# A change to a kernel

A Trainium2 kernel in raw Bass. Each change is traced through the code before it is run; then its result is given, and at the end why.

## The inputs

From the reference program:

~~~python
D_MODEL = 1024
BATCH = 1
SEQ = 512
DEPTH = 1
DEC_BATCH = 8
DEC_SEQ = 16
PAST_LEN = 512
CHUNK = 64
N_MEM = 256
EPS = 1e-6
GDN_HEADS = 4
GDN_DK = 128
GDN_DV = 128
GDN_CONV = 4
GDN_QK = GDN_HEADS * GDN_DK
GDN_V = GDN_HEADS * GDN_DV
GDN_CONV_DIM = 2 * GDN_QK + GDN_V
SC_DIM = 256
SC_GROUPS = 4
SC_CONV = 3
SB_HEADS = 4
SB_DH = 64
SB_W = SB_HEADS * SB_DH
SB_BLOCK = 128
D_MIX = GDN_V + SC_DIM + SB_W
IN_SIZES = (GDN_QK, GDN_QK, GDN_V, GDN_V, GDN_HEADS, GDN_HEADS,
            SC_DIM, SC_DIM, SC_DIM, SB_W, SB_W, SB_W)
D_IN = 2 * GDN_QK + 2 * GDN_V + 2 * GDN_HEADS + 3 * SC_DIM + 3 * SB_W
MEM_HEADS = 4
MEM_DH = 128
MEM_W = MEM_HEADS * MEM_DH
D_FF = 2816
FFN_CONV = 3
kernel_name = "hybrid_streaming_encoder_step"
F32 = jnp.float32
~~~

The reference program's inputs, by name, type and shape:

~~~text
x_prompt: float32 [1, 512, 1024]
x_sample: float32 [8, 16, 1024]
mem_prompt: float32 [1, 256, 1024]
state_gdn: float32 [1, 8, 4, 128, 128]
cache_gdn_conv: float32 [1, 8, 3, 1536]
cache_sc_conv: float32 [1, 8, 2, 256]
cache_sb_k: float32 [1, 8, 512, 4, 64]
cache_sb_v: float32 [1, 8, 512, 4, 64]
cache_mem_k: float32 [1, 8, 256, 4, 128]
cache_mem_v: float32 [1, 8, 256, 4, 128]
cache_ffn_conv: float32 [1, 8, 2, 2816]
norm_mix_g: float32 [1, 1024]
w_in: float32 [1, 1024, 3592]
gdn_conv_w: float32 [1, 4, 1536]
gdn_A_log: float32 [1, 4]
gdn_dt_bias: float32 [1, 4]
gdn_norm_g: float32 [1, 128]
sc_conv_w: float32 [1, 3, 256]
sc_norm_g: float32 [1, 256]
sb_norm_g: float32 [1, 256]
w_mix_out: float32 [1, 1024, 1024]
norm_mem_g: float32 [1, 1024]
mem_in_norm_g: float32 [1, 1024]
w_mq: float32 [1, 1024, 512]
w_mk: float32 [1, 1024, 512]
w_mv: float32 [1, 1024, 512]
mq_norm_g: float32 [1, 128]
mk_norm_g: float32 [1, 128]
w_mo: float32 [1, 512, 1024]
norm_ffn_g: float32 [1, 1024]
w_gate: float32 [1, 1024, 2816]
w_up: float32 [1, 1024, 2816]
ffn_conv_w: float32 [1, 3, 2816]
w_down: float32 [1, 2816, 1024]
~~~

## The kernel

This version passes the check below. Parts that the changes do not touch are left out, as marked.

~~~python
import concourse.bass as bass
from concourse import mybir
from contextlib import ExitStack
import math
F32 = mybir.dt.float32
F32R = mybir.dt.float32r
ALU = mybir.AluOpType
ACT = mybir.ActivationFunctionType
AX = mybir.AxisListType
P = 128
D_MODEL, SEQ, DEC_BATCH, DEC_SEQ, PAST_LEN = 1024, 512, 8, 16, 512
KD = D_MODEL // P
TOK = SEQ + DEC_BATCH * DEC_SEQ
PT = SEQ // P
NT = TOK // P
HALF = TOK // 2
N_MEM, EPS = 256, 1e-6
HEADS, DK = 4, 128
# ... lines 19 to 31 left out
BLOCK = 64
# ... lines 33 to 43 left out
EARLY = 1152
# ... lines 45 to 54 left out
DEEP = 4
# ... lines 56 to 61 left out
def hybrid_step(nc, A, O):
    ctx = ExitStack()
    with ctx:
# ... lines 65 to 83 left out
        att_a = [at(f"att_a{n}", [P, 640], R0 + 5152 * n) for n in range(DEEP)]
        att_m = [at(f"att_m{n}", [P, 648], R0 + 5152 * n + 2560 if n < 3 else MEMV) for n in range(DEEP)]
        att_t = [t[:, 0:640] for t in att_m]
# ... lines 87 to 99 left out
        XTb = [at(f"XTb{n}", [P, HEADS, BLOCK], R0 + TILE * (1, 1, 3, 3, 5)[n] + BT * (n % 2)) for n in range(NT)]
        Xb = [at(f"Xb{n}", [P, HEADS, BLOCK], MEMV - 4096 + BT * n if n < PT else R0 + TILE * 5 + BT) for n in range(NT)]
        lmb = [at(f"lmb{n}", [P, HEADS, BLOCK], MEMV + BT * n if n < PT else CQ + BT * (n - PT)) for n in range(LM_RING)]
# ... lines 103 to 116 left out
        sumrow = at("sumrow", [P, TOK], EARLY + 4 * 2560)
# ... lines 118 to 127 left out
        cq_odd = [at(f"cq_odd{n}", [P, SEQ], o) for n, o in enumerate((R0 + 18016, R3 + 38912))]
# ... lines 129 to 145 left out
        probs = [at(f"probs{n}", [P, HEADS, N_MEM], R3 + 30720 + 4096 * n) for n in range(2)]
        probT = [at(f"probT{n}", [P, HEADS, 2, P], R3 + 38912 + 4096 * n) for n in range(2)]
# ... lines 148 to 155 left out
        shi = [at(f"shi{n}", [P, half_block, HALF], o, F32R) for n, o in enumerate(S_HI)]
        u1, u2, u3 = [at(f"u{n + 1}", [P, HALF], R5 + 3328 + 15360 + HALF * 4 * n) for n in range(3)]
        v1, v2, v3 = [at(f"v{n + 1}", [P, HALF], (RF + 3 * TILE, R0 + 12288, R0 + 13568)[n]) for n in range(3)]
        lead_hi, lead_lo = [at(f"lead_{n}", [P, LEAD, TOK], R0 + LEAD * TOK * 4 * i, F32R) for i, n in enumerate(("hi", "lo"))]
        first_hi, first_lo = [at(f"first_{n}", [P, FIRST, TOK], EARLY + FIRST * TOK * 4 * i, F32R) for i, n in enumerate(("hi", "lo"))]
# ... lines 161 to 169 left out
        LTb = [at(f"LTb{n}", [P, HEADS, BLOCK], at_cb + BT * n) for n in range(NT)]
# ... lines 171 to 174 left out
        ident = keep("ident", [P, P])
# ... lines 176 to 186 left out
        S_LO.append(at_r5[0])
        slo = [at(f"slo{n}", [P, half_block, HALF], o, F32R) for n, o in enumerate(S_LO)]
        sraw = [at(f"sraw{n}", [P, half_block, HALF], o) for n, o in enumerate(S_LO)]
        xq = {(0, 0): at("xq11", [P, half_block, HALF], RF), (0, 1): at("xq12", [P, half_block, HALF], at_ones),
              (1, 0): at("xq21", [P, half_block, HALF], R3 + 51200), (1, 1): at("xq22", [P, half_block, HALF], R3 + 46080)}
        bident = keep("bident", [P, BLOCK])
# ... lines 193 to 230 left out
        bank = [ctx.enter_context(nc.psum_tensor(f"bank{b}", [P, 512], F32)) for b in range(8)]
        bank_full = [sem(f"bank_full{b}") for b in range(8)]
        bank_free = [sem(f"bank_free{b}") for b in range(8)]
        w_loaded = [sem(f"w_loaded{n}") for n in range(3)]
        s = {n: sem(n) for n in (
            "eps_ready", "ident_ready", "consts", "small_loaded", "gains_loaded", "w_first", "w_first_lo", *[f"x_loaded{n}" for n in range(X_PARTS)], "ones_ready", "xhi_ready", "xlo_ready", "sqx_ready", "sqs_ready", "rx_ready",
            "hf_ready", "hhi_ready", "hlo_ready", "mrow_loaded", "memT_loaded", "mem_hi", "mem_lo", "mk_rstd", "pz_ready", "rstd_ready", "xn_ready", "h_hi_ready",
# ... lines 238 to 244 left out
            "quarters", "s_raw", "s_hi", "s_lo", *[f"t{n}_{k}" for n in ("raw", "hi", "lo") for k in ("gate", "up")],
            "rows_kept", "rows_back", "tap_ready", "out_y", "dve_chain", "act_chain", "pool_chain")}
        def flat(t):
# ... lines 248 to 253 stand in the diff
            return t.rearrange("p a (b c t) -> p a b c t", b=DEC_BATCH // 2, c=2)[:, :, :, n, :]
        def act_slots(n):
            if n < LEAD:
# ... lines 257 to 261 left out
        def half64(g):
            return slice(BLOCK * g, BLOCK * g + BLOCK)
        def packed(b):
            return bank[b][:, 0:HEADS * BLOCK].rearrange("p (a b) -> p a b", a=HEADS)
        def tri(i):
# ... lines 267 to 274 stand in the diff
        ring_at = {name: 0 for name in rings}
        ring = ["main"]
        ksteps = [0]
        ends = {}
        def filled(eng, key):
            b, n = use[key]
            eng.wait_ge(bank_full[b], n)
            return b
        def evacuated(eng, key):
            b, n = use[key]
            eng.wait_ge(bank_free[b], n)
# ... lines 286 to 289 left out
        def is_sample(n):
            return SB_ITEMS[n][0] == "s"
# ... lines 292 to 294 left out
        def passed(eng, key):
            kind, what = ends[key]
# ... lines 297 to 309 left out
        def cols(w, c0, n=256):
            blocks.append((w[:, c0:c0 + n].rearrange("(k p) c -> p k c", p=P), KD, n))
            return len(blocks) - 1
        def rows(w, k0, nk, c0):
            blocks.append((w[k0 * P:(k0 + nk) * P, c0:c0 + 512].rearrange("(k p) c -> p k c", p=P), nk, 512))
# ... lines 315 to 337 left out
        SB_ITEMS = [("p", h, i) for i in range(PT) for h in (0, 1)] + [("s", p, None) for p in range(4)] \
# ... lines 339 to 341 left out
        UNITS = [(name, i, c, h) for name, i in [("sC", B_SC), ("sx", B_SX)] + [(("qkv", n), b) for n, b in enumerate(B_QKV)]
# ... lines 343 to 345 left out
        EVENT_AT = {FIRST_EVENT + e * (len(UNITS) - 1 - FIRST_EVENT) // (EVENTS - 1): e for e in range(EVENTS)}
        assert len(EVENT_AT) == EVENTS
        SQUARE_AT = {u: c for c, u in enumerate((21, 22, 23, 24, 25, 26, 27, 28))}
        SUMS_AT = 29
        FILL = [(("z", n), b, c, h) for n, b in enumerate(B_Z) for c in range(2) for h in range(2)] \
            + [("sB", B_SB, c, h) for c in range(2) for h in range(2)]
        LM_ORDER = [(l, i) if i < PT else (l - 1, i) for l in range(1, LEVELS - 1)
                    for i in (range(NT) if 1 < l <= SAMPLE_LEVELS else range(PT))]
        LAG = 2
# ... lines 355 to 357 left out
        def _(pe):
            T = nc.tensor
            def take(key, long=False, at=None):
                at = "long" if long else at or ring[0]
                b = rings[at][ring_at[at] % len(rings[at])]
                ring_at[at] += 1
                turns[b] += 1
                use[key] = (b, turns[b])
                if turns[b] > 1:
                    pe.wait_ge(bank_free[b], turns[b] - 1)
                return b
            def done(ins, key):
                ins.then_inc(bank_full[use[key][0]], 1)
            def step(ins, key):
                ins.then_inc(s["kstep"], 1)
                ksteps[0] += 1
                ends[key] = ("k", ksteps[0])
            def across(name, i, hi, lo, cs=(0, 1), ready=lambda c, k: None):
                lo_cut(pe, i)
                wh, wl = wv(whi, i), wv(wlo, i)
                for c in cs:
                    keys = [(name, c, h) for h in range(2)]
                    bs = [take(k) for k in keys]
                    for k in range(KD):
                        ready(c, k)
                        for w, parts in ((wh, (hi, lo)), (wl, (hi,))):
                            for h in range(2):
                                for a in parts:
                                    ins = T.matmul(bank[bs[h]][:, 0:HALF], w[:, k, c * P:(c + 1) * P],
                                                   a[:, k, h * HALF:(h + 1) * HALF],
                                                   start=(k == 0 and w is wh and a is hi),
# ... lines 389 to 407 left out
            def unit(name, i, c, h, at="bulk", ks=range(KD)):
# ... lines 409 to 412 left out
                o = bank[take((name, c, h), at=at) if ks[0] == 0 else use[name, c, h][0]][:, 0:HALF]
# ... lines 414 to 432 left out
            def down(name, half, blks, left, tiles, ready=None, behind=lambda i: None, cut=lo_cut):
                keys = [(name, half, t) for t in range(tiles)]
# ... lines 435 to 437 left out
                for i in blks:
                    cut(pe, i)
                    wh, wl = wv(whi, i), wv(wlo, i)
                    for kk in range(blocks[i][1]):
                        if ready:
                            ready(half, k)
                        hi, lo = left(half, k)
                        for t in range(tiles):
                            o = bank[bs[t]][:, :]
                            T.matmul(o, hi[:, t * P:(t + 1) * P], wh[:, kk, :], start=(k == 0), stop=False)
                            T.matmul(o, hi[:, t * P:(t + 1) * P], wl[:, kk, :], start=False, stop=False)
                            ins = T.matmul(o, lo[:, t * P:(t + 1) * P], wh[:, kk, :], start=False, stop=(k == nk - 1))
# ... lines 450 to 458 left out
            def rows_tiles(name, half, blks, left, ts):
# ... lines 460 to 462 left out
                for i in blks:
# ... lines 464 to 466 left out
                    for b, t in zip(bs, ts):
                        tt = slice(t * P, (t + 1) * P)
                        for kk in range(blocks[i][1]):
                            hi, lo = left(half, k + kk)
                            T.matmul(bank[b][:, :], hi[:, tt], wh[:, kk, :], start=(k + kk == 0), stop=False)
                            T.matmul(bank[b][:, :], hi[:, tt], wl[:, kk, :], start=False, stop=False)
                            ins = T.matmul(bank[b][:, :], lo[:, tt], wh[:, kk, :], start=False, stop=(k + kk == nk - 1))
                        if i == blks[-1]:
                            done(ins, (name, half, t))
                    k += blocks[i][1]
                    if ts[-1] == NT - 1:
                        if k < nk:
# ... lines 479 to 492 stand in the diff
                    hp, h2 = divmod(x, 2)
                    b = take(("z", n, 0))
                    w = (i + 1) * P
                    q = cq_odd[hp][:, i * P:(i + 1) * P] if h2 else cq[:, hp, i * P:(i + 1) * P]
# ... lines 497 to 501 left out
                for b2 in range(2):
                    bt = 2 * x + b2
                    pe.wait_ge(s[f"k_cache_loaded{bt}"], 16)
                    for hp in range(2):
                        g = 2 * b2 + hp
                        r = slice(32 * g, 32 * g + 32)
                        last = T.matmul(bank[zo][r, :], qbl[:, hp, bt, :], kTs[bt][:, hp, :], start=True, stop=True)
                        if g == 3:
                            done(last, ("z", n, 0))
                        last = T.matmul(bank[zn][r, 0:P], qbl[:, hp, bt, :], kT[:, hp, SEQ:TOK], start=True, stop=True)
                        if g == 3:
                            done(last, ("z", n, 1))
            def turn_probs(n):
                kind, x, i = SB_ITEMS[n]
# ... lines 516 to 531 stand in the diff
                    for h2, n in enumerate((n0, n1)):
                        x = 2 * hp + h2
                        ins = T.matmul(bank[oc[hp]][64 * h2:64 * h2 + 64, i * P:(i + 1) * P],
                                       ckv[:, j, 256 + 64 * x:320 + 64 * x], att_t[n % DEEP][:, j * P:(j + 1) * P],
# ... lines 536 to 542 left out
            def values(n):
                kind, x, i = SB_ITEMS[n]
# ... lines 545 to 548 left out
                for g in range(2):
                    evacuated(pe, ("AT", n, g))
                a = att_t[n % DEEP]
# ... lines 552 to 562 left out
            def turn_values(n):
                x = SB_ITEMS[n][1]
# ... lines 565 to 567 left out
                ins = T.transpose(bank[oc[2]][:, x * P:(x + 1) * P], ovs[x % 2][:, :], ident[:, :])
# ... lines 569 to 576 left out
            def ready_x(h, k):
# ... lines 578 to 589 left out
                if k == 7:
# ... lines 591 to 593 left out
                    for t in range(NT):
                        ins = T.transpose(bank[b][:, 8 * t:8 * t + 8], rx[0:8, t * P:(t + 1) * P], ident[0:8, 0:8])
# ... lines 596 to 619 left out
            def turn_keys():
                for t in range(NT):
                    evacuated(pe, ("ck", 0, t))
                for hp in range(2):
                    for g, ts in enumerate(((0, 1, 2, 3), (4,))):
                        b = take(("kT", hp, g))
                        for j, t in enumerate(ts):
                            ins = T.transpose(bank[b][:, j * P:(j + 1) * P], ckv[:, t, hp * P:(hp + 1) * P], ident[:, :])
                        done(ins, ("kT", hp, g))
            def square_sums():
                pe.wait_ge(s["consts"], 1)
                bs = [take(("l2", h)) for h in range(2)]
                for part in range(2):
                    pe.wait_ge(s["sq_ready"], 4 * part + 4)
                    for h in range(2):
# ... lines 635 to 637 left out
                        if part == 1:
                            done(ins, ("l2", h))
            def norm_columns():
                for h in range(2):
                    evacuated(pe, ("l2", h))
                b = take(("norms", 0), long=True)
                for t in range(NT):
                    ins = T.matmul(bank[b][:, 8 * t:8 * t + 8], sumrow[:, t * P:(t + 1) * P],
                                   ident[:, :].rearrange("p (g r) -> p g r", r=32)[:, :, 0:2], start=True, stop=True)
                done(ins, ("norms", 0))
            ring[0] = "woven"
            for u, (name, i, c, h) in enumerate(UNITS):
# ... lines 650 to 653 left out
                if u == SUMS_AT:
                    square_sums()
                if u == SUMS_AT + 1:
# ... lines 657 to 663 left out
                scored, turned, valued, back = items_at(EVENT_AT[u])
                if turned is not None:
                    turn_probs(turned)
# ... lines 667 to 710 left out
            def level_products(n):
# ... lines 712 to 717 left out
                if n >= LAG:
                    l2, i2 = LM_ORDER[n - LAG]
                    evacuated(pe, ("Y", l2, i2))
                    dx = packed(take(("dX", l2, i2)))
                for h in range(HEADS):
                    if y is not None:
                        for g in range(2):
                            last_y = T.matmul(y[half64(1 - g), h, :], lmb[n % LM_RING][half64(g), h, :],
                                              Xb[i][half64(g), h, :], start=True, stop=True)
                        if h == HEADS - 1:
                            done(last_y, ("Y", l, i))
                    if dx is not None:
                        for g in range(2):
                            last_dx = T.matmul(dx[half64(g), h, :], Xb[i2][half64(g), h, :], XTb[i2][half64(g), h, :],
                                               start=True, stop=True)
                        if h == HEADS - 1:
                            done(last_dx, ("dX", l2, i2))
            def turn_vk(i):
                tt = slice(i * P, (i + 1) * P)
                for name, f0 in (("Vt", 8), ("Kt", 4)):
                    b = take((name, i))
                    for h in range(HEADS):
                        ins = T.transpose(bank[b][:, h * P:(h + 1) * P], qkvz[:, f0 + h, tt], ident[:, :])
# ... lines 741 to 747 left out
            upper, lower = half64(0), half64(1)
            for i in range(PT):
                evacuated(pe, ("dX", LEVELS - 2, i))
                b = take(("X", LEVELS - 2, i))
                for h in range(HEADS):
                    ins = T.transpose(packed(b)[upper, h, :], XT[i][upper, h, upper], ident[upper, upper])
# ... lines 754 to 809 left out
            def turn_sample_out():
                evacuated(pe, ("o", PT))
                b = take(("oT", 0))
                for h in range(HEADS):
                    ins = T.transpose(bank[b][:, h * P:(h + 1) * P], smp_o[:, h, :], ident[:, :])
# ... lines 815 to 880 left out
            for n in range(2, NT):
                rows_tiles("out", 1, B_OUT[1], left_y, (n,))
                for t in ((0, 1) if n == 2 else (n - 1,)):
                    turn_rows("norm2", t, xn2[t % 2], t + 1)
# ... lines 885 to 900 left out
                    step(ins, blks[0])
                else:
                    ends[blks[1]] = ("bank", (name, 0, 1))
            mk_banks = [take(("mk", 0, t)) for t in range(2)]
# ... lines 905 to 914 stand in the diff
                evacuated(pe, ("mk", 0, t))
                b = take(("memkT", t))
                for h in range(HEADS):
                    ins = T.transpose(bank[b][:, h * P:(h + 1) * P], mkout[:, t, h * P:(h + 1) * P], ident[:, :])
# ... lines 919 to 932 left out
            def query_columns():
# ... lines 934 to 936 left out
                for t in range(NT):
                    ins = T.matmul(bank[b][:, HEADS * t:HEADS * t + HEADS], qrow[:, t * P:(t + 1) * P],
                                   ident[:, :].rearrange("p (g r) -> p g r", r=32)[:, :, 0], start=True, stop=True)
# ... lines 940 to 944 left out
            def mem_scores(i):
                for g in range(2):
                    b = take(("ms", i, g))
                    for j in range(2):
                        h = 2 * g + j
                        ins = T.matmul(bank[b][:, j * N_MEM:(j + 1) * N_MEM], qm[:, h, i * P:(i + 1) * P], memkT[:, h, :],
                                       start=True, stop=True)
# ... lines 952 to 964 stand in the diff
                        evacuated(pe, ("mv", 0, t))
                for g in range(2):
                    evacuated(pe, ("pT", i, g))
                b = take(("om", i))
                for h in range(HEADS):
                    for nb in range(2):
                        ins = T.matmul(bank[b][:, h * P:(h + 1) * P], memv[:, nb, h * P:(h + 1) * P],
                                       probT[i % 2][:, h, nb, :], start=(nb == 0), stop=(nb == 1))
# ... lines 973 to 987 left out
            def sample_values():
                for g in range(2):
                    evacuated(pe, ("pT", PT, g))
                b = take(("oms", 0))
                for h in range(HEADS):
                    for nb in range(2):
                        for b2 in range(2):
                            for p in range(DEC_BATCH // 2):
                                bt, r = 2 * p + b2, slice(32 * p, 32 * p + 32)
                                if h == 0 and nb == 0:
                                    pe.wait_ge(s[f"v_cache_loaded{bt}"], 32)
                                ins = T.matmul(bank[b][r, h * P:(h + 1) * P], pz[b2][:, h, nb, r],
                                               mkraw[bt][:, nb, h * P:(h + 1) * P], start=(nb + b2 == 0), stop=(nb + b2 == 2))
                done(ins, ("oms", 0))
            def turn_sample_values():
                evacuated(pe, ("oms", 0))
                b = take(("om", PT))
                for h in range(HEADS):
                    ins = T.transpose(bank[b][:, h * P:(h + 1) * P], oms[:, h, :], ident[:, :])
# ... lines 1007 to 1048 left out
            def seven(kind, j):
# ... lines 1050 to 1052 left out
                def product(key, w, a):
                    o = bank[take(key)][:, 0:HALF]
# ... lines 1055 to 1058 left out
                    done(ins, key)
# ... lines 1060 to 1076 left out
                use[name, 1, 1] = use[name, 1, 0] if kind == "up" else use[name, "p5"]
# ... lines 1078 to 1091 left out
        def _(sp):
# ... lines 1093 to 1212 left out
            for half in range(2):
                for t in range(NT):
                    evacuated(sp, ("dn", half, t))
                    c = slice(512 * half, 512 * half + 512)
                    dst = O["y_prompt"][t * P:(t + 1) * P, c] if t < PT else O["y_sample"][:, c]
                    D(dst, xres[:, t, c]).then_inc(s["out_y"], 16)
# ... lines 1219 to 1222 left out
        def _(pool):
# ... lines 1224 to 1233 left out
            link(G.memset(ident[:, :], 0.0))
            sel(out=ident[:, :], in_=ident[:, :], compare_op=ALU.not_equal, fill=1.0, base=0, pattern=[[-1, P]],
                channel_multiplier=1).then_inc(s["ident_ready"], 1)
            def cut_lo(i):
                pool.wait_ge(s["w_hi_ready"], i + 1)
                G.tensor_tensor(wv(wlo, i), wv(wraw, i), wv(whi, i).bitcast(F32), ALU.subtract)\
# ... lines 1240 to 1242 left out
            link(G.tensor_tensor(add4[:, :], ident[:, 0:8], ident[:, 32:40], ALU.add))
            link(G.tensor_tensor(add4[:, :], add4[:, :], ident[:, 64:72], ALU.add))
            G.tensor_tensor(add4[:, :], add4[:, :], ident[:, 96:104], ALU.add).then_inc(s["add4_ready"], 1)
# ... lines 1246 to 1278 left out
            G.tensor_copy(lmask[:, 0, :], ident[:, :])
# ... lines 1280 to 1287 left out
            for l in range(LEVELS):
                up = lmask[:, l + 1, :] if l < LEVELS - 1 else uptri[:, :]
                link(G.tensor_tensor(lmask[:, l, :], up, lmask[:, l, :], ALU.subtract))
            link(G.tensor_copy(lmask[lower, 0:LEVELS - 1, upper], lmask[lower, 0:LEVELS - 1, lower]))
            link(G.tensor_copy(bident[upper, :], ident[upper, upper]))
            link(G.tensor_copy(bident[lower, :], ident[lower, lower]))
            link(G.tensor_tensor(newi[:, 0:P], same16[:, :], up16[:, :], ALU.subtract))
# ... lines 1295 to 1300 left out
            for n in past:
                evacuated(pool, ("z", n, 0))
                for t, v in ((att_a, 0.0), (att_m, 1.0)):
                    own = t[n % DEEP][:, 512:640]
# ... lines 1305 to 1312 left out
            def level_mask(n):
# ... lines 1314 to 1316 left out
                G.tensor_tensor(lmb[n % LM_RING][:, :, :], LTb[i][:, :, :], spread(lmask[:, l, upper], 1, [P, HEADS, BLOCK]),
                                ALU.mult).then_inc(s["lm_ready"], 1)
            def beta_source(i):
                if i >= 2:
                    filled(pool, ("brow", i - 2))
                G.tensor_tensor(rsrc[i % 2][1][:, :, :], spread(ident[:, :], 1, [P, HEADS, P]),
# ... lines 1323 to 1328 left out
            for i in range(NT):
# ... lines 1330 to 1336 left out
                link(G.tensor_tensor(XTb[i][:, :, :], LTb[i][:, :, :], spread(lmask[:, 0, upper], 1, [P, HEADS, BLOCK]), ALU.mult))
                G.tensor_tensor(XTb[i][:, :, :], spread(bident[:, :], 1, [P, HEADS, BLOCK]), XTb[i][:, :, :], ALU.subtract)\
# ... lines 1339 to 1360 left out
            for n, f in enumerate(GN):
# ... lines 1362 to 1364 left out
                G.tensor_tensor(mxlo[:, f, :], mixed(f), mxhi[:, f, :].bitcast(F32), ALU.subtract)\
# ... lines 1366 to 1376 left out
            def weight_sums(kind, j):
# ... lines 1378 to 1381 left out
                G.tensor_tensor(t[:, 0], corner(w, 0, 1), corner(w, 0, 0), ALU.subtract)
                G.tensor_tensor(corner(w, 0, 1), corner(w, 1, 1), corner(w, 0, 1), ALU.subtract).then_inc(s["traw_" + kind], 1)
                pool.wait_ge(s["traw_" + kind], 2 * seventh(kind, j) - 1)
                link(G.tensor_tensor(t[:, 1], corner(w, 1, 1), t[:, 0], ALU.subtract))
                G.tensor_tensor(t[:, 2], corner(w, 1, 0), t[:, 1], ALU.subtract).then_inc(s["traw_" + kind], 1)
# ... lines 1387 to 1391 left out
        def _(act_e):
# ... lines 1393 to 1411 left out
                    V(thi[kind][:, :, :, :], traw[kind][:, :, :, :], ACT.Copy).then_inc(s["thi_" + kind], 1)
            def rstd(col, n=1, width=D_MODEL, sem="rstd_ready"):
                link(V(stat[:, 1, col:col + n], stat[:, 0, col:col + n], ACT.Ln, bias=epsc[:, :], scale=1.0 / width))
                V(stat[:, 2, col:col + n], stat[:, 1, col:col + n], ACT.Exp, scale=-0.5).then_inc(s[sem], 1)
# ... lines 1416 to 1422 stand in the diff
            e.wait_ge(s["gains_loaded"], 16)
            def token_hi(p):
                e.wait_ge(s[f"x_loaded{p}"], 16)
                for k in (2 * p, 2 * p + 1):
# ... lines 1427 to 1467 left out
            def conv_half(ct, key, h):
                t = cb[ct % 2]
                b = filled(e, key)
# ... lines 1471 to 1482 left out
                e.wait_ge(s["silu_done"], c + 1)
                V(sqA[c][:, :], qkvz[:, c, :], ACT.Square).then_inc(s["sq_ready"], 1)
            scale = SB_DH ** -0.5
            def sb_in(n):
# ... lines 1487 to 1493 stand in the diff
                        passed(e, ("av", n - DEEP))
                for g, (c0, c1) in enumerate(((640 - w, 640),) if kind == "p" else ((0, 512), (512, 640))):
                    b = filled(e, ("z", n, g))
                    z = bank[b][:, 0:c1 - c0]
                    V(att_a[n % DEEP][:, c0:c1], z, ACT.Sigmoid, scale=scale)
# ... lines 1499 to 1508 stand in the diff
            def to_sbuf(dst, keys):
                for h in range(2):
                    to_sbuf_half(dst, keys[h], h)
            cut_hi(B_SC)
# ... lines 1513 to 1525 left out
            def keys_out():
                for hp in range(2):
                    for g, (c0, w) in enumerate(((0, SEQ), (SEQ, P))):
# ... lines 1529 to 1533 left out
            def samples_to_yc():
                b = filled(e, ("oc", 2))
                for h2 in range(2):
                    r = slice(64 * h2, 64 * h2 + 64)
                    for hp in range(2):
                        src = bank[b][r, :].rearrange("p (b a q t) -> p b a q t", b=DEC_BATCH, a=2, q=2)[:, :, hp, h2, :]
                        ins = V(yc[r, hp, SEQ:TOK].rearrange("p (b t) -> p b t", b=DEC_BATCH), src, ACT.Copy)
                ins.then_inc(bank_free[b], 1)
            def values_out(n):
                x = SB_ITEMS[n][1]
                if x >= 2:
                    passed(e, ("av", n - 2))
                b = filled(e, ("ov", n))
                V(ovs[x % 2][:, :], bank[b][:, 0:P], ACT.Copy).then_inc(bank_free[b], 1)
            for u, (name, i, c, h) in enumerate(UNITS):
                if c == 0 and h == 0:
# ... lines 1550 to 1555 stand in the diff
                    values_out(valued)
                if name == "sC":
                    to_sbuf_half(scC[:, c, :], key, h)
                elif name != "sx":
# ... lines 1560 to 1563 left out
                    conv_half(ct, key, h)
# ... lines 1565 to 1570 left out
                    to_yc(0)
                if back == N_S + 3:
                    samples_to_yc()
                if h == 1 and ct >= 1:
# ... lines 1575 to 1582 stand in the diff
            to_yc(1)
            e.preload_act_table_set(LN_EXP)
            def decay_source(i):
                if i >= 2:
# ... lines 1587 to 1589 left out
                for h in range(HEADS):
                    ins = V(qdiag[i % 2][:, h, :], ident[:, :], ACT.Copy, scale=lnr[:, i, h, 0:1])
# ... lines 1592 to 1609 left out
            def blocks_out(i):
                e.wait_ge(s["lt_ready"], i + 1)
                for g in range(2):
                    ins = V(LTb[i][half64(g), :, :], LT[i][half64(g), :, half64(g)], ACT.Copy)
                ins.then_inc(s["lb_ready"], 1)
            for i in range(NT):
# ... lines 1616 to 1628 left out
                V(scr[6 + i % 2][:, :, :], quad(b), ACT.Exp).then_inc(bank_free[b], 1)
# ... lines 1630 to 1637 left out
            for n, (l, i) in enumerate(LM_ORDER):
# ... lines 1639 to 1641 left out
                for g in range(2):
                    ins = V(Xb[i][half64(g), :, :], packed(b)[half64(1 - g), :, :], ACT.Copy)
# ... lines 1644 to 1648 left out
            upper, lower = half64(0), half64(1)
# ... lines 1650 to 1659 left out
            def w_part(i):
                b = filled(e, ("wT", i))
                if i < PT:
                    ins = V(scr[6 + i % 2][:, :, :], quad(b), ACT.Copy, scale=-1.0)
                else:
                    for n in range(2):
                        ins = V(apart(apart_w[:, n, :, :], n), apart(quad(b), n), ACT.Copy, scale=-1.0)
                ins.then_inc(bank_free[b], 1)
            def vn_part(i):
                b = filled(e, ("vn", i))
                V((smp_vn if i == PT else scr[8 + i % 2])[:, :, :], quad(b), ACT.Copy).then_inc(bank_free[b], 1)
            def o_part(i):
                b = filled(e, ("o", i) if i < PT else ("oT", 0))
                V(qkvz[:, 0:HEADS, i * P:(i + 1) * P], quad(b), ACT.Copy).then_inc(bank_free[b], 1)
# ... lines 1674 to 1688 left out
            for i in range(PT):
# ... lines 1690 to 1696 left out
                elif i == 1:
                    b = filled(e, ("o", PT))
                    V(smp_o[:, :, :], quad(b), ACT.Copy).then_inc(bank_free[b], 1)
# ... lines 1700 to 1722 left out
            for n in range(NT):
# ... lines 1724 to 1727 left out
                if n >= 1:
                    norm_hi("norm2", n - 1)
            cut_hi(B_MQ[0])
            norm_hi("norm2", PT)
# ... lines 1732 to 1748 left out
            for t in range(2):
                b = filled(e, ("memkT", t))
                V(memkT[:, :, t * P:(t + 1) * P], quad(b), ACT.Copy).then_inc(bank_free[b], 1)
            query_out(3)
            to_sbuf(qrow, [("mqn", g) for g in range(2)])
# ... lines 1754 to 1760 left out
            def soft(i):
                e.wait_ge(s["max_ready"], i + 1)
                if i >= 2:
                    filled(e, ("pT", i - 2, 1))
                for h in range(HEADS):
                    b = filled(e, ("ms", i, h // 2)) if h % 2 == 0 else b
                    ins = V(probs[i % 2][:, h, :], bank[b][:, (h % 2) * N_MEM:(h % 2 + 1) * N_MEM], ACT.Exp,
                            bias=mstat[:, 1, i, h:h + 1], scale=qscale[:, 0, i, h:h + 1], accum_out=mstat[:, 2, i, h:h + 1])
                    if h % 2:
                        ins.then_inc(bank_free[b], 1)
            def prob_turned(i):
                if i >= 2:
# ... lines 1773 to 1779 stand in the diff
                V(omhi[:, :, i * P:(i + 1) * P], quad(b), ACT.Copy).then_inc(s["om_hi"], 1)
            def sample_probs_turned():
                e.wait_ge(s["pz_ready"], 1)
                for g in range(2):
                    b = filled(e, ("pT", PT, g))
                    for n in range(2):
                        ins = V(apart(pz[n][:, 2 * g:2 * g + 2, :, :].rearrange("p h n t -> p (h n) t"), n), apart(quad(b), n), ACT.Copy)
# ... lines 1787 to 1806 left out
            V(oms[:, :, :], quad(b), ACT.Copy).then_inc(bank_free[b], 1)
# ... lines 1808 to 1890 left out
        def _(dve):
# ... lines 1892 to 1897 left out
            def cut_lo(i):
# ... lines 1899 to 1902 left out
                V.tensor_tensor(wv(wlo, i), wv(wraw, i), wv(whi, i).bitcast(F32), ALU.subtract)\
                    .then_inc(s["w_lo_dve"], 1)
            for t in cb:
                V.memset(t[:, 0:PAD], 0.0)
            def lo_part(kind, n, hi, lo):
                for g in range(2):
# ... lines 1909 to 1915 stand in the diff
                V.scalar_tensor_tensor(out=xT[:, k, :], in0=xT[:, k, :], scalar=gains[:, 0, k:k + 1], in1=rx[:, :],
                                       op0=ALU.mult, op1=ALU.mult).then_inc(s["hf_ready"], 1)
            def hidden_lo(k):
                dve.wait_ge(s["hhi_ready"], k + 1)
                V.tensor_tensor(hlo[:, k, :], xT[:, k, :], hhi[:, k, :].bitcast(F32), ALU.subtract).then_inc(s["hlo_ready"], 1)
            def token_lo(k):
                dve.wait_ge(s["xhi_ready"], k + 1)
                V.scalar_tensor_tensor(out=xlo[:, k, :], in0=xT[:, k, :], scalar=gains[:, 0, k:k + 1],
                                       in1=xhi[:, k, :].bitcast(F32), op0=ALU.mult, op1=ALU.subtract).then_inc(s["xlo_ready"], 1)
# ... lines 1925 to 1936 left out
            V.tensor_tensor(wlo[0][:, 0:first], wraw[0][:, 0:first], whi[0][:, 0:first].bitcast(F32), ALU.subtract)\
# ... lines 1938 to 1942 left out
            V.tensor_tensor(wlo[0][:, first:BLK], wraw[0][:, first:BLK], whi[0][:, first:BLK].bitcast(F32), ALU.subtract)\
# ... lines 1944 to 2035 left out
            def weights(n):
                kind, x, i = SB_ITEMS[n]
# ... lines 2038 to 2043 left out
                a, m = att_a[n % DEEP], att_m[n % DEEP]
# ... lines 2045 to 2064 left out
            def log_norms():
                evacuated(dve, ("norms", 0))
                link(V.tensor_tensor(ratio[:, :, :], lnr[:, :, :, 1], lnr[:, :, :, 0], ALU.subtract))
# ... lines 2068 to 2072 left out
            for u, (name, i, c, h) in enumerate(UNITS):
# ... lines 2074 to 2123 left out
            for i in range(NT):
# ... lines 2125 to 2132 left out
                V.tensor_tensor(qkD[i][:, :, :], quad(b), d, ALU.mult).then_inc(bank_free[b], 1)
                b = filled(dve, ("kk", i))
                V.tensor_tensor(LT[i][:, :, :], quad(b), d, ALU.mult).then_inc(bank_free[b], 1)
# ... lines 2136 to 2139 left out
                V.tensor_tensor(LT[i][:, :, :], LT[i][:, :, :], quad(b), ALU.mult).then_inc(bank_free[b], 1)
# ... lines 2141 to 2159 left out
            for n, (l, i) in enumerate(LM_ORDER):
# ... lines 2161 to 2167 left out
                if l < last_level(i):
                    V.tensor_tensor(XTb[i][:, :, :], XTb[i][:, :, :], packed(b), ALU.subtract).then_inc(bank_free[b], 1)
# ... lines 2170 to 2181 left out
            for i in range(PT):
                b = filled(dve, ("dX", LEVELS - 1, i))
                V.tensor_copy(XT[i][half64(0), :, half64(1)], packed(b)[half64(0), :, :]).then_inc(bank_free[b], 1)
# ... lines 2185 to 2211 left out
            for i in range(PT):
                b = filled(dve, ("dS", i))
                if i == 0:
                    V.tensor_copy(stP[0][:, :, :], quad(b)).then_inc(bank_free[b], 1)
# ... lines 2216 to 2246 left out
            def scaled_rows(kind, n, base, g, xn):
                evacuated(dve, ({"norm2": "out", "norm3": "mo"}[kind], 1, n))
                dve.wait_ge(s["rstd_ready"], {"norm2": 1, "norm3": 1 + NT}[kind] + n)
# ... lines 2250 to 2308 left out
            def om_part(i):
# ... lines 2310 to 2312 left out
                V.tensor_tensor(omlo[:, :, c], quad(b), omhi[:, :, c].bitcast(F32), ALU.subtract).then_inc(bank_free[b], 1)
# ... lines 2314 to 2369 left out
            def act_lo(n):
                half, k = divmod(n, FT)
                dve.wait_ge(s["ahi_ready"], n + 1)
                hi, lo = act_slots(n)
                V.tensor_tensor(lo, act[:, k, :], hi.bitcast(F32), ALU.subtract).then_inc(s["alo_ready"], 1)
            def token_sums():
# ... lines 2376 to 2388 left out
                V.tensor_tensor(raw[3], x(0, 1), raw[1], ALU.subtract).then_inc(s["s_raw"], 4)
# ... lines 2390 to 2394 left out
            def weight_sums(kind, j):
# ... lines 2396 to 2402 left out
                V.tensor_tensor(corner(w, 0, 1), corner(w, 1, 1), corner(w, 0, 1), ALU.subtract).then_inc(s["traw_" + kind], 1)
                dve.wait_ge(s["traw_" + kind], 2 * seventh(kind, j) - 1)
                link(V.tensor_tensor(t[:, 1], corner(w, 1, 1), t[:, 0], ALU.subtract))
                V.tensor_tensor(t[:, 2], corner(w, 1, 0), t[:, 1], ALU.subtract).then_inc(s["traw_" + kind], 1)
# ... lines 2407 to 2550 left out
def kernel(**inputs):
# ... lines 2552 to 2561 left out
    for name, shape, _ in _OUTS:
        O[name] = nc.dram_tensor(f"out_{name}", shape, F32, kind="ExternalOutput").ap()
# ... lines 2564 to 2571 left out
~~~

## The check

Each version is built for the chip and then run in the instruction-level simulator with its race detector on. The run must end, and the outputs must be finite and agree with the reference within bounds. A version can fail by a data race, a semaphore race, a deadlock, NaN or inf, wrong values, a read of memory that it has not written, or a refusal by the build. The simulator fills memory that was never written with NaN and refuses most reads of bytes that still belong to an earlier tile. The race detector takes semaphore waits and drains, with what follows from them, as order. Queue order serves between TensorE's matmuls and transposes, except in the row-tile case below; on another engine it does not order a compute instruction's write after an earlier compute instruction's read, whatever the distance. It also counts as data races, when nothing orders them, two engines on one PSUM bank and 32-partition quadrant, reads included; two matmuls from different row tiles of one tiling mode into one bank and quadrant; and two Pool instructions in which different Q7 cores both read or both write the same 16 partitions, the cores being counted from each operand's start partition. A wait on an engine's compute instruction covers its earlier compute instructions. Most reads of SBUF or PSUM bytes last written under another tensor's name are refused, padding included.

## Change 1, to the kernel above

~~~diff
--- before.py
+++ after.py
@@ -248,6 +248,8 @@
             return t[:, :, :].rearrange("p a b -> p (a b)")
         def quad(b):
             return bank[b][:, :].rearrange("p (a b) -> p a b", a=4)
+        def eighths(b):
+            return bank[b][:, :].rearrange("p (a b) -> p a b", a=8)
         def conv_s(t):
             return t[:, PAD + SEQ:PAD + SEQ + DEC_BATCH * (PAD + DEC_SEQ)].rearrange("p (b t) -> p b t", b=DEC_BATCH)
         def apart(t, n):
@@ -267,8 +269,6 @@
             return uptri if i < PT else up16
         def mixed(f):
             return qkvz[:, f, :] if f < 4 else yb[:, f - 4, :] if f < 6 else yc[:, f - 6, :]
-        def at_banks(n):
-            return 1 if SB_ITEMS[n][0] == "p" else 2
         turns = [0] * 8
         use = {}
         rings = {"all": tuple(range(8)), "main": (0, 1, 2, 3, 4, 5), "long": (6, 7), "bulk": (0, 1, 2), "woven": (3, 4, 5), "few": (0, 1), "cq": (5, 7, 0, 1), "out": (0, 1, 2, 3, 4), "sums": (5, 6, 7), "tail": (5, 6, 7, 0, 1, 2, 3, 4), "gdn": (2, 3, 4, 5, 6, 7)}
@@ -479,14 +479,22 @@
                             step(ins, i)
                         else:
                             ends[i] = ("bank", (name, half, NT - 1))
+            def turn_quarters(outs, srcs):
+                for j, src in enumerate(srcs):
+                    last = []
+                    for g in range(2):
+                        for c in range(2):
+                            ins = T.matmul(bank[use[outs[g]][0]][half64(c), BLOCK * j:BLOCK * j + BLOCK],
+                                           src[half64(g), half64(c)], ident[half64(g), half64(g)], start=True, stop=True)
+                        last.append(ins)
+                for ins, key in zip(last, outs):
+                    done(ins, key)
             def turn_rows(kind, n, src, ready):
                 pe.wait_ge(s["xn_ready"], ready)
-                for g in range(2):
-                    b = take((kind, n, g))
-                    for j in range(4):
-                        ins = T.transpose(bank[b][:, j * P:(j + 1) * P], src[:, (4 * g + j) * P:(4 * g + j + 1) * P],
-                                          ident[:, :])
-                    done(ins, (kind, n, g))
+                outs = [(kind, n, g) for g in range(2)]
+                for key in outs:
+                    take(key)
+                turn_quarters(outs, [src[:, k * P:(k + 1) * P] for k in range(KD)])
             def scores(n):
                 kind, x, i = SB_ITEMS[n]
                 if kind == "p":
@@ -516,16 +524,15 @@
                 pe.wait_ge(s["A_ready"], n + 1)
                 nb = i + 1 if kind == "p" else 5
                 lo = 640 - nb * P
-                for g in range((nb + 3) // 4):
-                    b = take(("AT", n, g))
-                    for j in range(4 * g, min(nb, 4 * g + 4)):
-                        ins = T.transpose(bank[b][:, (j % 4) * P:(j % 4 + 1) * P],
-                                          att_a[n % DEEP][:, lo + j * P:lo + (j + 1) * P], ident[:, :])
-                    done(ins, ("AT", n, g))
+                outs = [("AT", n, g) for g in range(2)]
+                for key in outs:
+                    take(key)
+                turn_quarters(outs, [att_a[n % DEEP][:, lo + j * P:lo + (j + 1) * P] for j in range(nb)])
             oc = {}
             def values_of_pair(n0, n1, hp, i):
                 for n in (n0, n1):
-                    evacuated(pe, ("AT", n, 0))
+                    for g in range(2):
+                        evacuated(pe, ("AT", n, g))
                 if hp not in oc:
                     oc[hp] = take(("oc", hp), long=True)
                 for j in range(i + 1):
@@ -905,10 +912,10 @@
             memory_rows("mk", B_MK, 0, mk_banks)
             memory_rows("mk", B_MK, 1, mk_banks,
                         behind=lambda kk: turn_rows("norm2", PT, xn2[PT % 2], NT) if kk == 0 else None)
-            for h, tiles in ((0, (0, 1, 2)), (1, (3, PT))):
-                for n in tiles:
-                    for g in range(2):
-                        evacuated(pe, ("norm2", n, g))
+            turned = [(n, g) for n in range(NT) for g in range(2)]
+            for h in range(2):
+                for n, g in turned[NT * h:NT * h + NT]:
+                    evacuated(pe, ("norm2", n, g))
                 across_half(("mq", 0), B_MQ[0], h)
             across(("mq", 1), B_MQ[1], hhi, hlo, cs=(0,))
             for t in range(2):
@@ -952,13 +959,19 @@
                     done(ins, ("ms", i, g))
             def mem_probs(i):
                 pe.wait_ge(s["prob_ready"], i + 1)
+                outs = [("pT", i, g) for g in range(2)]
+                if i < PT:
+                    for key in outs:
+                        take(key)
+                    turn_quarters(outs, [probs[i % 2][:, h, nb * P:(nb + 1) * P] for h in range(HEADS) for nb in range(2)])
+                    return
                 for g in range(2):
-                    b = take(("pT", i, g))
+                    b = take(outs[g])
                     for j in range(4):
                         h, nb = 2 * g + j // 2, j % 2
                         ins = T.transpose(bank[b][:, j * P:(j + 1) * P], probs[i % 2][:, h, nb * P:(nb + 1) * P],
                                           ident[:, :])
-                    done(ins, ("pT", i, g))
+                    done(ins, outs[g])
             def mem_values(i):
                 if i == 0:
                     for t in range(2):
@@ -1416,7 +1429,7 @@
             def hi_part(kind, n, dst):
                 for g in range(2):
                     b = filled(e, (kind, n, g))
-                    V(dst[:, 4 * g:4 * g + 4], quad(b), ACT.Copy).then_inc(s["h_hi_ready"], 1)
+                    V(dst[:, :, half64(g)], eighths(b), ACT.Copy).then_inc(s["h_hi_ready"], 1)
             LN_EXP = "natural_log_exp_and_others"
             e.preload_act_table_set(LN_EXP)
             e.wait_ge(s["eps_ready"], 1)
@@ -1487,7 +1500,7 @@
                 kind, x, i = SB_ITEMS[n]
                 w = (i + 1) * P if kind == "p" else 640
                 if n >= DEEP:
-                    filled(e, ("AT", n - DEEP, at_banks(n - DEEP) - 1))
+                    filled(e, ("AT", n - DEEP, 1))
                     if is_sample(n - DEEP):
                         filled(e, ("ov", n - DEEP))
                     else:
@@ -1499,10 +1512,10 @@
                     V(att_m[n % DEEP][:, c0:c1], z, ACT.Sigmoid, scale=-scale).then_inc(bank_free[b], 1)
             def sb_turned(n):
                 nb = SB_ITEMS[n][2] + 1 if SB_ITEMS[n][0] == "p" else 5
-                for g in range(at_banks(n)):
+                for g in range(2):
                     b = filled(e, ("AT", n, g))
-                    w = min(4, nb - 4 * g) * P
-                    V(att_t[n % DEEP][:, 512 * g:512 * g + w], bank[b][:, 0:w], ACT.Copy).then_inc(bank_free[b], 1)
+                    V(att_t[n % DEEP].rearrange("p (a b) -> p a b", b=P)[:, 0:nb, half64(g)], eighths(b)[:, 0:nb, :], ACT.Copy)\
+                        .then_inc(bank_free[b], 1)
             def to_sbuf_half(dst, key, h):
                 b = filled(e, key)
                 V(dst[:, h * HALF:(h + 1) * HALF], bank[b][:, 0:HALF], ACT.Copy).then_inc(bank_free[b], 1)
@@ -1550,6 +1563,8 @@
                     cut_hi(i + 1)
                 key, ct = (name, c, h), (u - 8) // 2
                 scored, turned, valued, back = items_at(EVENT_AT[u]) if u in EVENT_AT else (None,) * 4
+                if u == SUMS_AT:
+                    to_sbuf(sumrow, [("l2", h) for h in range(2)])
                 if turned is not None:
                     sb_turned(turned)
                 if valued is not None and is_sample(valued):
@@ -1575,8 +1590,6 @@
                     gate(ct - 1)
                 if u in SQUARE_AT:
                     square(SQUARE_AT[u])
-                if u == SUMS_AT:
-                    to_sbuf(sumrow, [("l2", h) for h in range(2)])
             cut_hi(B_Z[1])
             z_out(0)
             gate(11)
@@ -1773,7 +1786,7 @@
                     filled(e, ("om", i - 2))
                 for g in range(2):
                     b = filled(e, ("pT", i, g))
-                    V(probT[i % 2][:, 2 * g:2 * g + 2, :, :].rearrange("p h n t -> p (h n t)"), bank[b][:, :], ACT.Copy)\
+                    V(probT[i % 2][:, :, :, half64(g)].rearrange("p h n t -> p (h n) t"), eighths(b), ACT.Copy)\
                         .then_inc(bank_free[b], 1)
             def om_part(i):
                 b = filled(e, ("om", i))
@@ -1909,7 +1922,7 @@
                     lo_part.count += 1
                     dve.wait_ge(s["h_hi_ready"], lo_part.count)
                     b, _ = use[(kind, n, g)]
-                    V.tensor_tensor(lo[:, 4 * g:4 * g + 4], quad(b), hi[:, 4 * g:4 * g + 4].bitcast(F32), ALU.subtract)\
+                    V.tensor_tensor(lo[:, :, half64(g)], eighths(b), hi[:, :, half64(g)].bitcast(F32), ALU.subtract)\
                         .then_inc(bank_free[b], 1)
             lo_part.count = 0
             def hidden(k):
~~~

### Trace

1. Hunks in the diff's order.
- `eighths(b)`: a PSUM bank viewed as [128, 8, 64].
- `at_banks` removed.
- `turn_quarters` added; `turn_rows` takes two banks first and uses it.
- `turn_probs`: always two "AT" banks; `values_of_pair` waits for both.
- "mq" waits: list `turned`, split five and five.
- `mem_probs`: quarters for i < PT, the old transposes for PT.
- ACT: `hi_part`, `sb_in`, `sb_turned`, `prob_turned` re-indexed; sumrow copy moved ahead of `sb_turned`.
- DVE: `lo_part` re-indexed.

2. Values of `turn_quarters`. The stationary operand is `src[half64(g), half64(c)]` and the moving one `ident[half64(g), half64(g)]`. The Trainium skill's TensorE page gives lhsT.T @ rhs, so out[m, n] = src[64g+n, 64c+m]. It lands on partition 64c+m, column 64j+n of bank outs[g]. First trip j=0, g=0, c=0: rows 0-63 of src go to columns 0-63, partitions 0-63. Middle j=3, g=1, c=0: bank outs[1], columns 192-255. Last j=7, g=1, c=1: columns 448-511, partitions 64-127. Bank g therefore holds, for each block j, the transposed columns 64g to 64g+63, and 8*64 = 512 fp32 fills one bank exactly. Every product has start and stop True, so stale written-bits do not matter.

3. Do two row tiles meet in one bank? Row tile is g, and g also picks the bank through `use[outs[g]][0]`. Bank outs[0] sees only rows 0-63 and outs[1] only rows 64-127. The two `take` calls are consecutive on one ring; the smallest printed ring has two entries, so the banks differ. Inside one bank, c=0 and c=1 are column tiles on disjoint quadrants. An older user of the bank, perhaps of another row tile, is closed by `pe.wait_ge(bank_free[b], turns[b] - 1)`, which follows its evacuation.

4. Completion. After the last j, `last` holds the c=1 products of g=0 and g=1. `done` puts one bank_full increment on each. The g=0 mark comes after all writes to outs[0], and the g=1 mark is the last instruction of all. The skill's TensorE page says matmuls complete in program order, even across tiles. ACT reading outs[0] while g=1 still runs touches another bank. Source reuse: `filled(e, ("AT", n - DEEP, 1))` and `filled(e, ("pT", i - 2, 1))` wait on the g=1 mark, hence on every read of src, also for prompt items that formerly had only bank 0. The xn2 reuse wait is left out.

5. Operand legality. fp32 operands start at partition 0 or 64, output at 0 or 64, K = M = N = 64. `level_products` already uses that geometry in both combinations. Could zero times garbage give NaN? For prompt items the sigmoids fill `640 - w` to 640 and the transposes read from lo = 640 - nb*P, the same span. Sample items fill 0:640 over four groups of 32 rows. probs is fully written by four Exp calls. All sources are finite on 128 rows.

6. `sb_turned`. Destination: att_t as [128, 5, 128], cut to [0:nb, half64(g)]. Item i=0: nb=1, columns 0-63 then 64-127. i=3: nb=4, g=1 writes 64-127, 192-255, up to 448-511. Sample: nb=5, to 639. The source `eighths(b)[:, 0:nb, :]` covers only columns written by nb trips. The two writes together cover the nb*128 columns the old code wrote, under the same tensor name. A reader now needs both halves: `values_of_pair` has `for g in range(2)` with `evacuated`, and `values` already loops over both g.

7. `hi_part` and `lo_part`. dst[:, :, half64(g)] is [128, 8, 64], matching `eighths`. `lo_part` has one PSUM input and waits for h_hi_ready per half, as before; bank_free comes from it alone. Does "mq" wait for enough? HALF = 640/2 = 320, so half 0 needs tokens 0-319: tiles 0, 1 and columns 0-63 of tile 2. `turned[0:5]` is (0,0),(0,1),(1,0),(1,1),(2,0), exactly that. Half 1 gets (2,1),(3,0),(3,1),(4,0),(4,1), which is 320-639. The old split waited for all of tile 2; the new one is narrower and sufficient because g is now a token half. Consumers of "norm3" are in left-out lines; no printed line waits for it by feature half.

8. `mem_probs`. The source list runs h outer, nb inner, so block j = 2h + nb. `probT[:, :, :, half64(g)]` merged over (h n) has a uniform step of 128 elements and eight entries, so j matches. `mem_values` waits for both pT halves. For i = PT the old transposes remain, and `sample_probs_turned` still reads `quad(b)` as heads 2g and 2g+1.

9. Ring deadlock at the woven banks (3, 4, 5). Prompt items now take two. At u = 29 the PE runs `square_sums` (L0, L1), then, if that unit carries a turned item, `turn_probs` takes the third bank and L0's. L0 is freed by ACT's sumrow copy. Were that copy after `sb_turned`, ACT would wait for AT while PE waits for L0. The moved lines `if u == SUMS_AT: to_sbuf(sumrow, ...)` now come before `sb_turned`. Do they wait for anything later? l2 needs sq_ready 8; `SQUARE_AT` places square 7 at unit 28, earlier on ACT, and the PE issues the sums before that unit's event. The cycle is open.

10. Other events: AT0, AT1, then z or ov reuse slots three takes back. Those earlier z banks are released by `sb_in` of earlier units and ov by `values_out`, ahead of the next `sb_turned` on ACT. Sample items already ran with two AT banks on this ring. Taking both banks before the first product in `turn_rows` and `mem_probs` delays only on older uses, whose printed evacuators come earlier in ACT or DVE order. Parts of the event order are left out.

11. The moved sumrow write: its bytes are unchanged, it moves within one unit only, and it still follows the l2 products through `filled`. `norm_columns` waits for both l2 evacuations. Removed `at_banks` has no remaining printed caller.

12. Weighing. The riskiest accesses are the row-tiled writes and the narrower mq wait. The first closes on `use[outs[g]][0]` tying bank to row tile; the second on HALF = 320 falling on the half of tile 2. The three-bank ring closes on the moved copy. What stays open is only left-out order, notably norm3 readers and event details. The forecast is a pass.

Verdict before the run: it passes the check (chance of passing: 84 in 100).

### Result

The version passed the check. It also gave the right result on a Trainium2 chip.

## Why change 1 passed

A near version deadlocked:

~~~text
DeadlockException: Deadlock detected!
simulate(): machine quiescent with 59 timeline(s) still parked — deadlock:
  core 0 I-10372: parked on SemWait { wait: SyncWait { sync_type: semaphore, id: 110, ant_name: Some("bank_free2"), wait_mode: sem_ge_imm, wait_value: Some(12), wait_reg: None }, receive_overhead_ns: 7 }
  core 0 I-1970: parked on SemWait { wait: SyncWait { sync_type: semaphore, id: 113, ant_name: Some("bank_free5"), wait_mode: sem_ge_imm, wait_value: Some(25), wait_reg: None }, receive_overhead_ns: 29 }
[cut]
~~~

From that version to this one:

~~~diff
--- before.py
+++ after.py
@@ -1564,4 +1564,6 @@
                 key, ct = (name, c, h), (u - 8) // 2
                 scored, turned, valued, back = items_at(EVENT_AT[u]) if u in EVENT_AT else (None,) * 4
+                if u == SUMS_AT:
+                    to_sbuf(sumrow, [("l2", h) for h in range(2)])
                 if turned is not None:
                     sb_turned(turned)
@@ -1589,6 +1591,4 @@
                 if u in SQUARE_AT:
                     square(SQUARE_AT[u])
-                if u == SUMS_AT:
-                    to_sbuf(sumrow, [("l2", h) for h in range(2)])
             cut_hi(B_Z[1])
             z_out(0)
~~~

The easiest place to break is the three-bank woven ring at `u == SUMS_AT`. There `square_sums` does `bs = [take(("l2", h)) for h in range(2)]`, and a `turn_probs` in the same unit now takes two banks for a prompt item where it formerly took one. With `"woven": (3, 4, 5)` the fourth take wraps to the first l2 bank. The rule is in the code: `take` issues `pe.wait_ge(bank_free[b], turns[b] - 1)`, and that bank is freed only by ACT's `to_sbuf(sumrow, ...)`.

The passing version puts that copy ahead of `sb_turned(turned)`, so ACT frees the l2 banks before it waits for either AT bank.

The near version differs only in having the copy at the end of the unit. ACT would then wait in `filled(e, ("AT", n, g))` for products that TensorE cannot start, while TensorE waits for the l2 bank. The message has I-1970 parked on `bank_free5` at 25, a woven bank: likely this take. The wait on `bank_free2` at 12 is likely a knock-on, since bank 2 is outside that ring.

The row-tile risk is closed by `bank[use[outs[g]][0]]`, which gives each row tile its own bank.

The trace in hindsight. The forecast was right. Step 9 decided it: it derived the wrap to the first l2 bank and predicted the cycle that the near version met with the copy after `sb_turned`. Step 9 left open whether unit 29 carries a turned item, since the values behind `EVENT_AT` are left out; the near version's deadlock makes that likely. Step 10 rested on left-out event order for the takes after `turn_probs`, and step 7 on left-out "norm3" readers; the pass settles both for the schedule that was run.

To carry over. When a change makes one step take more banks from a small ring, count the takes between a bank's take and its reuse, and check that the evacuating engine frees that bank before it waits for the step that reuses it.
